# A change to a kernel

A Trainium2 kernel in Tile for eight cores. Each change is traced through the code before it is run; then its result is given, and at the end why.

## The inputs

From the reference program:

~~~python
D_MODEL = 2048
BATCH = 1
SEQ = 256
DEPTH = 1
N_META = 16
MIX_WIDTH = D_MODEL
POOL_WIDTH = MIX_WIDTH // 2
CONV_WIDTH = MIX_WIDTH - POOL_WIDTH
POOL_WINDOWS = (2, 4, 8, 16)
N_POOL_GROUPS = len(POOL_WINDOWS)
POOL_GROUP_DIM = POOL_WIDTH // N_POOL_GROUPS
CONV_HEADS = 8
CONV_KSIZE = 31
IN_WIDTH = POOL_WIDTH + 2 * CONV_WIDTH
PEER_HEADS = 8
PEER_NKEYS = 128
PEER_EXPERTS = PEER_NKEYS * PEER_NKEYS
PEER_QDIM = 256
PEER_HALF = PEER_QDIM // 2
PEER_TOPK = 16
PEER_ROWS = 16
RMS_EPS = 1e-6
LN_EPS = 1e-5
kernel_name = "hymba_pool_conformer_peer_block"
_drawn_inputs = setup_float32
def setup_float32(seed: int = 0) -> dict:
    key = jax.random.key(0)
    ks = jax.random.split(key, 20)
    f32 = jnp.float32
    D, L = D_MODEL, DEPTH
    def nrm(k, shape, scale):
        return jax.random.normal(k, shape, f32) * scale
    return {
        "x": nrm(ks[0], (BATCH, SEQ, D), 1.0),
        "meta_tokens": nrm(ks[1], (N_META, D), 1.0),
        "mix_norm_g": 1.0 + nrm(ks[2], (L, D), 0.02),
        "w_in": nrm(ks[3], (L, D, IN_WIDTH), D ** -0.5),
        "pool_w": nrm(ks[4], (L, N_POOL_GROUPS, POOL_GROUP_DIM, POOL_GROUP_DIM), POOL_GROUP_DIM ** -0.5),
        "pool_scale": 1.0 + nrm(ks[5], (L, POOL_WIDTH), 0.02),
        "conv_dw_w": nrm(ks[6], (L, CONV_KSIZE, CONV_WIDTH), CONV_KSIZE ** -0.5),
        "conv_dw_b": nrm(ks[7], (L, CONV_WIDTH), 0.02),
        "conv_ln_g": 1.0 + nrm(ks[8], (L, CONV_WIDTH), 0.02),
        "conv_ln_b": nrm(ks[9], (L, CONV_WIDTH), 0.02),
        "conv_pw_w": nrm(ks[10], (L, CONV_WIDTH, CONV_WIDTH), CONV_WIDTH ** -0.5),
        "conv_pw_b": nrm(ks[11], (L, CONV_WIDTH), 0.02),
        "w_out": nrm(ks[12], (L, MIX_WIDTH, D), MIX_WIDTH ** -0.5),
        "ffn_norm_g": 1.0 + nrm(ks[13], (L, D), 0.02),
        "peer_wq": nrm(ks[14], (L, D, PEER_HEADS * PEER_QDIM), D ** -0.5),
        "peer_keys": nrm(ks[15], (L, PEER_HEADS, 2, PEER_NKEYS, PEER_HALF), PEER_HALF ** -0.5),
        "peer_down": nrm(ks[16], (L, PEER_EXPERTS, D), D ** -0.5),
        "peer_up": nrm(ks[17], (L, PEER_EXPERTS, D), 0.5),
        "final_norm_g": 1.0 + nrm(ks[18], (D,), 0.02),
    }
def setup_float32(seed=0):
    import zlib
    import numpy as np
    out = dict(_drawn_inputs(seed))
    spreads = {}
    factors = {}
    for name, (base, spread) in spreads.items():
        noise = np.random.default_rng([zlib.crc32(name.encode()), seed]).standard_normal(out[name].shape)
        drawn = base * np.exp(spread * noise) if base else spread * noise
        out[name] = __import__('jax').numpy.asarray(drawn.astype(out[name].dtype))
    for name, factor in factors.items():
        out[name] = (out[name] * factor).astype(out[name].dtype)
    return out
def setup_inputs():
    return {k: jnp.asarray(v).astype(jnp.bfloat16) for k, v in setup_float32(0).items()}
~~~

## The kernel

This version passes the check below. Parts that the changes do not touch are left out, as marked.

~~~python
from contextlib import ExitStack
from concourse import mybir
import concourse.bass as bass
BF = mybir.dt.bfloat16
F32 = mybir.dt.float32
U32 = mybir.dt.uint32
ALU = mybir.AluOpType
AF = mybir.ActivationFunctionType
AX = mybir.AxisListType
X8 = ("core_a", "core_b", "hbm")
RG = [list(range(8))]
P = 128
D = 2048
T = 256
NM = 16
TT = T + NM
RMS_EPS = 1e-6
LN_EPS = 1e-5
NEG = -3.0e38
DEPTH = 3
RING = 6
WQ_AT = (8, 9, 10, 11)
def input_shard_spec():
    return {
        "conv_dw_w": (None, None, X8),
        "conv_dw_b": (None, X8),
        "pool_scale": (None, X8),
        "conv_pw_w": (None, None, X8),
        "conv_pw_b": (None, X8),
        "w_out": (None, None, X8),
        "ffn_norm_g": (None, X8),
        "final_norm_g": (X8,),
        "peer_wq": (None, None, X8),
        "peer_keys": (None, X8, None, None, None),
        "peer_down": (None, X8, None),
        "peer_up": (None, X8, None),
    }
def kernel(tc, ins, outs):
# ... lines 39 to 43 left out
    SYNC = mybir.DependencyInfo(mybir.DependencyClass.Sync, mybir.DependencyReason.DATA)
    chain = []
    class Ordered:
        def __init__(self, eng):
            self.eng = eng
        def __getattr__(self, op):
            f = getattr(self.eng, op)
            def call(*args, **kw):
                return tc.keep_in_program_order(f(*args, **kw))
            return call
    pe, dve, act_, pool, sp = (Ordered(e) for e in (nc.tensor, nc.vector, nc.scalar, nc.gpsimd, nc.sync))
    act_.preload_act_table(AF.Silu)
    def load(dst, src, paced=True):
        i = sp.dma_start(out=dst, in_=src)
        if paced:
            if len(chain) >= DEPTH:
                tc.add_manual_dep(i.ins, chain[-DEPTH].ins.name, SYNC, reason="pace loads")
            chain.append(i)
        return i
    with tc.sbuf_pool(name="persist", bufs=1) as pp:
        def T1(shape, dt, name):
            return pp.tile(shape, dt, name=name)
# ... lines 66 to 73 left out
        V16 = lambda t: t[:].bitcast(BF)
        dT = T1([P, 8, 2048], F32, "dT")
        dTv = dT[:].rearrange("p k e -> p (k e)").bitcast(BF).rearrange("p (k e two) -> p k e two", k=8, two=2)
        gel = [T1([P, 2048], BF, f"gel{a}") for a in range(2)]
        act = [T1([P, 16, P], BF, f"act{a}") for a in range(2)]
        wq = T1([P, 16, 256], BF, "wq")
        keysT = T1([P, 2, P], F32, "keysT")
        h2t = T1([P, 2, 256], F32, "h2t")
        gfin = T1([P, 256], F32, "gfin")
        rs3 = T1([P, 2], F32, "rs3")
        ident = T1([P, P], BF, "ident")
        identf = T1([P, P], F32, "identf")
        onesf = T1([P, P], F32, "onesf")
        onesb = T1([P, 1], BF, "onesb")
# ... lines 88 to 90 left out
        def rsqrt(ap, n):
            pool.tensor_tensor(ap, ap, mhalf[:, 0:n], ALU.pow)
        with tc.collective(replica_groups=RG, sems=16,
                           shared_outs=[t[:] for t in f1 + b1 + f3 + bk]) as cc, ExitStack() as ctx:
            sems = list(cc.sems)
            sent = {}
            def gather(dst, src, k):
                sent[k] = dst, cc.remote_dma_broadcast_einops(dst, src, remote_sem=sems[k], repeat="R p f -> S p R f")
            def scatter(dst, src, k):
                sent[k] = dst, cc.remote_dma_broadcast_einops(dst, src, remote_sem=sems[k],
                                                              rearrange="R p S f -> S p R f")
            def arrive(k):
                dst, n = sent[k]
                cc.wait_inc(sems[k], n, acquire=[dst])
            ptp = ctx.enter_context(tc.psum_pool(name="ptp", bufs=2))
            with tc.psum_pool(name="pfl", bufs=2) as pfl, tc.psum_pool(name="pmm", bufs=4) as pmm:
                ring = []
                wqsrc = ins["peer_wq"][0].rearrange("(r p two) c -> p r (two c)", p=P, two=2)
                dnt = pp.tile([P, RING, 512], F32, name="dnt")
                evac = [0]
                late_loads = []
                def next_piece():
                    n = len(ring)
                    if n == 32:
                        return
                    if n in WQ_AT:
                        q = WQ_AT.index(n)
                        load(wq[:, 4 * q:4 * q + 4].rearrange("p (r two) c -> p r (two c)", two=2),
                             wqsrc[:, 2 * q:2 * q + 2])
                    i, b = n // 2, n % 2
                    load(dnt[:, n % RING, :].bitcast(BF), ins["peer_down"][0, i * P:(i + 1) * P, b * 1024:(b + 1) * 1024])
                    ring.append(n)
                def fill(cnt, engines="DA", defer=False):
                    todo = []
                    for _ in range(cnt):
                        n = evac[0]
                        if n == 32:
                            break
                        evac[0] += 1
                        i, b = n // 2, n % 2
                        t = pfl.tile([P, 512], F32, name="tf")
                        for k in range(4):
                            pe.transpose(t[:, k * P:(k + 1) * P], dnt[:, n % RING, k * P:(k + 1) * P], identf[:])
                        todo.append((t[:].rearrange("p (k e) -> p k e", k=4),
                                     dT[:, b * 4:(b + 1) * 4, i * P:(i + 1) * P], engines[n % len(engines)]))
                        if not defer:
                            drain(todo)
                    return todo
                def drain(todo):
                    while todo:
                        src, dst, eng = todo.pop(0)
                        if eng == "A":
                            act_.copy(dst, src)
                        else:
                            dve.tensor_copy(dst, src)
                        next_piece()
                        if late_loads:
                            late_loads[0](2 if len(ring) < 32 else 4)
                def MM():
                    return pmm.tile([P, 512], F32, name="mm")
                def TP():
                    return ptp.tile([P, 1024], BF, name="tp")
                hg = lambda a, k: V16(f3[a])[:, k // 2, (k % 2) * P:(k % 2 + 1) * P]
                def scores(a):
                    arrive(4 + a)
                    st3 = T1([P, 1], F32, f"st3{a}")
                    dve.tensor_reduce(st3[:], f3[a][:, :, 128:129].rearrange("p r s -> p s r"), AX.X, ALU.add)
                    dve.tensor_scalar(rs3[:, a:a + 1], st3[:], 1.0 / D, RMS_EPS, ALU.mult, ALU.add)
                    rsqrt(rs3[:, a:a + 1], 1)
                    qT = pp.tile([P, 2, P], F32, name="qT")
                    pq = MM()
                    for q in range(2):
                        for k in range(16):
                            pe.matmul(pq[:, q * P:(q + 1) * P], wq[:, k, q * P:(q + 1) * P], hg(a, k),
                                             start=(k == 0), stop=(k == 15))
                    act_.copy(qT[:], pq[:, 0:256].rearrange("p (a b) -> p a b", a=2))
                    s = T1([P, 2, P], F32, f"s{a}")
                    ps = MM()
                    for q in range(2):
                        pe.matmul(ps[:, q * P:(q + 1) * P], qT[:, q, :], keysT[:, q, :], start=True, stop=True)
                    act_.activation(s[:], ps[:, 0:256].rearrange("p (q n) -> p q n", q=2), AF.Copy,
                                         scale=rs3[:, a:a + 1])
                    return s
                def top16(vals, idx, src, tmp):
                    dve.max(out=vals[:, 0:8], in_=src)
                    dve.match_replace(tmp, vals[:, 0:8], src, NEG)
                    dve.max(out=vals[:, 8:16], in_=tmp)
                    dve.max_index(idx[:, 0:8], vals[:, 0:8], src)
                    dve.max_index(idx[:, 8:16], vals[:, 8:16], tmp)
                pack = [T1([P, 3, 16], BF, f"pack{a}") for a in range(2)]
# ... lines 181 to 183 left out
                def lists(a, s):
                    s2 = work[:].rearrange("p (q n) -> p q n", q=2)
                    for q in range(2):
                        top16(v[a][:, q], vi[a][:, q], s[:, q], s2[:, q])
                def route(a):
                    tv = T1([P, 16], F32, f"tv{a}")
                    pos = T1([P, 16], U32, f"pos{a}")
                    cand = pp.tile([P, 256], F32, name="cand")
                    cand2 = work
                    dve.tensor_tensor(cand[:].rearrange("p (i j) -> p i j", i=16),
                                      v[a][:, 0, :].unsqueeze(2).to_broadcast([P, 16, 16]),
                                      v[a][:, 1, :].unsqueeze(1).to_broadcast([P, 16, 16]), ALU.add)
                    top16(tv[:], pos[:], cand[:], cand2[:])
                    nm = T1([P, 1], F32, f"nm{a}")
                    dve.tensor_scalar(nm[:], tv[:, 0:1], -0.5, None, ALU.mult)
                    ex = T1([P, 16], F32, f"ex{a}")
                    act_.activation(ex[:], tv[:], AF.Tanh, scale=0.5, bias=nm[:])
                    den = T1([P, 16], F32, f"den{a}")
                    sm = T1([P, 1], F32, f"sm{a}")
                    vif = T1([P, 2, 16], BF, f"vif{a}")
                    ji = T1([P, 2, 16], U32, f"ji{a}")
                    jf = T1([P, 2, 16], BF, f"jf{a}")
                    eq = work[:].bitcast(BF).rearrange("p (q i j) -> p q i j", q=2, i=16)
                    dve.tensor_copy(vif[:], vi[a][:])
                    dve.tensor_scalar(ji[:, 0, :], pos[:], 4, None, ALU.logical_shift_right)
                    dve.tensor_scalar(ji[:, 1, :], pos[:], 15, None, ALU.bitwise_and)
                    dve.tensor_copy(jf[:], ji[:])
                    for q in range(2):
                        dve.tensor_tensor(eq[:, q], jf[:, q].unsqueeze(2).to_broadcast([P, 16, 16]),
                                          iota[:, 0:16].unsqueeze(1).to_broadcast([P, 16, 16]), ALU.is_equal)
                        dve.tensor_tensor(eq[:, q], eq[:, q],
                                          vif[:, q].unsqueeze(1).to_broadcast([P, 16, 16]), ALU.mult)
                        with nc.allow_low_precision("indices below 128 are exact"):
                            dve.tensor_reduce(pack[a][:, q, :], eq[:, q], AX.X, ALU.add)
                    dve.tensor_scalar(den[:], ex[:], -1.0, 1.0, ALU.mult, ALU.add)
                    dve.reciprocal(den[:], den[:])
                    dve.scalar_tensor_tensor(ex[:], ex[:], 1.0, den[:], ALU.add, ALU.mult, accum_out=sm[:])
                    dve.reciprocal(sm[:], sm[:])
                    dve.tensor_scalar(pack[a][:, 2, :], ex[:], sm[:], None, ALU.mult)
                def send_routes(a):
                    t = TP()
                    pe.transpose(t[0:48, 0:P], pack[a][:].rearrange("p v k -> p (v k)"), ident[:])
                    dve.tensor_copy(pk[a][:], t[0:48, 0:P])
                    n = 0
                    for w in range(3):
                        n += cc.remote_dma_broadcast_einops(bk[a][:, w, :], pk[a][w * 16:(w + 1) * 16, :],
                                                            remote_sem=sems[6 + a], repeat="R k t -> S (R k) t")
                    sent[6 + a] = bk[a][:], n
                GSs = wq[:].rearrange("p (a s h) t -> p a s (h t)", a=2, s=8)
                def gates_mine(a):
                    arrive(6 + a)
                    mine = T1([P, 3, 16], F32, f"mine{a}")
                    dve.tensor_copy(mine[:], bk[a][:, :, bass.ds(pid * 16, 16)])
                    return mine
                def gates(a, mine, t4):
                    GSv = GSs[:, a].rearrange("p s (i t) -> p s i t", t=16)
                    A = pp.tile([P, 4, P], BF, name="A")
                    B = pp.tile([P, 4, P], BF, name="B")
                    pg = MM()
                    for u in range(4):
                        tt = t4 * 4 + u
                        dve.tensor_scalar(A[:, u, :], iota[:], mine[:, 0, tt:tt + 1], mine[:, 2, tt:tt + 1],
                                          ALU.is_equal, ALU.mult)
                        (dve if u < 2 else pool).tensor_scalar(B[:, u, :], iota[:], mine[:, 1, tt:tt + 1], None,
                                                              ALU.is_equal)
                        pe.matmul(pg[:, u * P:(u + 1) * P], B[:, u, :], A[:, u, :], start=True, stop=True)
                    act_.copy(GSv[:, :, :, t4 * 4:(t4 + 1) * 4].rearrange("p s i u -> p u s i"),
                              pg[:].rearrange("p (u s i) -> p u s i", u=4, s=8))
                def send_gates(a):
                    scatter(V16(f1[a])[:, :, 0:256], GSs[:, a], 8 + a)
                def hidden(a, j, part=None):
                    if part != 1:
                        hidden.ph = MM()
                    ph = hidden.ph
                    for k in range(0 if part != 1 else 8, 16 if part != 0 else 8):
                        pe.matmul(ph[:], hg(a, k), dTv[:, k // 2, j * 512:(j + 1) * 512, k % 2], start=(k == 0), stop=(k == 15))
                    if part != 0:
                        act_.activation(gel[a][:, j * 512:(j + 1) * 512], ph[:], AF.Gelu, scale=rs3[:, a:a + 1])
                def gated(a):
                    arrive(8 + a)
                    G = V16(f1[a])[:, :, 0:256].rearrange("p r (i t) -> p i r t", t=16)
# ... lines 265 to 271 left out
                                act[a][:, b * 8 + h * 4:b * 8 + h * 4 + 4].rearrange("p i (r t) -> p i r t", t=16),
                                t[:, h * 512:(h + 1) * 512].rearrange("p (i r t) -> p i r t", i=4, t=16),
                                G[:, b * 8 + h * 4:b * 8 + h * 4 + 4], ALU.mult)
                with tc.sbuf_pool(name="early", bufs=1) as ep:
                    def E1(shape, dt, name):
                        return ep.tile(shape, dt, name=name)
                    junk = E1([P, 256], BF, "junk")
                    dve.memset(junk[:], 0.0)
                    def warm(n):
                        t = MM()
                        for _ in range(n):
                            pe.matmul(t[:, 0:256], junk[:, 0:P], junk[:], start=True, stop=True)
                    warm(15)
                    spare = lambda k: dT[:, k, 1024:2048].bitcast(BF)
                    xt = [spare(a) for a in range(2)]
                    mt = wq[0:NM, 0:8, :].rearrange("p a b -> p (a b)")
                    mt2 = E1([P, 256], BF, "mt2")
                    win = [spare(2 + j).rearrange("p (k c) -> p k c", k=16) for j in range(3)]
                    vr1 = E1([48, P], BF, "vr1")
                    vr2 = E1([22, P], BF, "vr2")
                    vcol = E1([P, 72], F32, "vcol")
                    wsrc = ins["w_in"][0].rearrange("(k p) c -> p k c", p=P)
                    rows = lambda ap, n: ap.rearrange("(a b) -> a b", a=n) if len(ap.shape) == 1 else ap
                    act_.dma_start(out=vr1[0:16, :], in_=rows(ins["mix_norm_g"][0], 16))
                    load(xt[0], ins["x"][0, 0:P, :], False)
                    act_.dma_start(out=vr1[16:47, :], in_=ins["conv_dw_w"][0])
                    act_.dma_start(out=vr1[47:48, :], in_=rows(ins["conv_dw_b"][0], 1))
                    load(mt2[:], ins["meta_tokens"][:, :].flatten().rearrange("(p f) -> p f", p=P), False)
                    load(mt, ins["meta_tokens"][:, :], False)
                    load(win[1], wsrc[:, :, bass.ds(pid * P + 1024, P)], False)
                    load(win[2], wsrc[:, :, bass.ds(pid * P + 2048, P)], False)
                    load(win[0], wsrc[:, :, bass.ds(pid * P, P)], False)
                    load(xt[1], ins["x"][0, P:T, :], False)
                    def small_loads():
                        for r0, n, ap in ((0, 8, ins["conv_ln_g"][0]), (8, 8, ins["conv_ln_b"][0]),
                                          (16, 1, ins["pool_scale"][0]), (17, 1, ins["conv_pw_b"][0]),
                                          (18, 2, ins["ffn_norm_g"][0].rearrange("(p two) -> two p", two=2)), (20, 2, ins["final_norm_g"][:])):
                            pool.dma_start(out=vr2[r0:r0 + n, :], in_=rows(ap, n))
                    pwl = E1([P, 2, P], BF, "pwl")
                    pww = E1([P, 8, P], BF, "pww")
                    xo = E1([P, 2, 256], BF, "xo")
                    wo = E1([P, 16, 256], BF, "wo")
                    keyt = E1([P, 2, P], BF, "keyt")
                    load(pww[:], ins["conv_pw_w"][0].rearrange("(k p) c -> p k c", p=P))
                    load(pwl[:], ins["pool_w"][0, bass.ds(grp, 1), :, bass.ds(half * P, P)]
                         .rearrange("o (j p) c -> p (o j) c", p=P))
                    load(xo[:], ins["x"][0].rearrange("(a p) d -> p a d", p=P)[:, :, bass.ds(pid * 256, 256)])
                    load(keyt[:], ins["peer_keys"][0, 0].rearrange("q n d -> n q d"))
                    wosrc = ins["w_out"][0].rearrange("(k p) c -> p k c", p=P)
                    pool.memset(onesf[:], 1.0)
                    pool.affine_select(out=identf[:], in_=onesf[:], compare_op=ALU.is_equal, fill=0.0, base=0,
                                            pattern=[[-1, P]], channel_multiplier=1)
                    pool.tensor_copy(ident[:], identf[:])
                    pool.memset(onesb[:], 1.0)
                    pool.iota(iota[:], pattern=[[1, P]], base=0, channel_multiplier=0,
                                   allow_small_or_imprecise_dtypes=True)
                    sel8 = E1([P, NM], F32, "sel8")
                    pool.memset(sel8[:], 1.0)
                    pool.affine_select(out=sel8[:], in_=sel8[:], compare_op=ALU.is_ge, fill=0.0, base=0,
                                            pattern=[[-8, NM]], channel_multiplier=1)
                    pool.affine_select(out=sel8[:], in_=sel8[:], compare_op=ALU.is_ge, fill=0.0, base=7,
# ... lines 333 to 341 left out
                    V = lambda c: vcol[:, c:c + 1]
# ... lines 343 to 349 left out
                    def stats(a):
                        if a == 0:
                            act_.activation(gel[1][:, 0:256], mt2[:], AF.Square, accum_out=ssq[:, 2:3])
                            act_.activation(gel[0][:, 0:D], xt[0], AF.Square, accum_out=ssq[:, 0:1])
                            pm_ = MM()
                            pe.matmul(pm_[0:NM, 0:1], sel8[:], ssq[:, 2:3], start=True, stop=True)
                            dve.tensor_scalar(rc[0:NM, 2:3], pm_[0:NM, 0:1], 1.0 / D, RMS_EPS, ALU.mult, ALU.add)
                            dve.tensor_scalar(rc[:, 0:1], ssq[:, 0:1], 1.0 / D, RMS_EPS, ALU.mult, ALU.add)
                            pool.tensor_tensor(rc[:, 0:3:2], rc[:, 0:3:2], mhalf[:, 0:2], ALU.pow)
                        else:
                            act_.activation(gel[0][:, 0:D], xt[1], AF.Square, accum_out=ssq[:, 1:2])
                            dve.tensor_scalar(rc[:, 1:2], ssq[:, 1:2], 1.0 / D, RMS_EPS, ALU.mult, ALU.add)
                            rsqrt(rc[:, 1:2], 1)
                    def spread(a):
                        if a == 0:
                            dve.tensor_scalar(dg[0:NM, 0:NM], identf[0:NM, 0:NM], rc[0:NM, 2:3], None, ALU.mult)
                        c0, c1 = (0, NM + P) if a == 0 else (NM + P, TT)
                        dve.tensor_scalar(dg[:, c1 - P:c1], identf[:], rc[:, a:a + 1], None, ALU.mult)
                        prs = MM()
                        pe.matmul(prs[:, 0:c1 - c0], onesf[:], dg[:, c0:c1], start=True, stop=True)
                        dve.tensor_copy(rstd[:, c0:c1], prs[:, 0:c1 - c0])
                    def transposes(a, between=None):
                        gain = lambda k0, kn, w: vcol[:, k0:k0 + kn].unsqueeze(2).to_broadcast([P, kn, w])
                        for b in range(2):
                            t = TP()
                            for k in range(8):
                                pe.transpose(t[:, k * P:(k + 1) * P], xt[a][:, (b * 8 + k) * P:(b * 8 + k + 1) * P], ident[:])
                            if between:
                                between()
                                between = None
                            if b == 0:
                                dve.tensor_tensor(xT[:, 0:8, NM + a * P:NM + (a + 1) * P],
                                                  t[:].rearrange("p (k t) -> p k t", k=8), gain(0, 8, P), ALU.mult)
                                continue
                            for k in range(8):
                                dst, src = xT[:, 8 + k, NM + a * P:NM + (a + 1) * P], t[:, k * P:(k + 1) * P]
                                if k < 6:
                                    act_.activation(dst, src, AF.Copy, scale=V(8 + k))
                                else:
                                    dve.tensor_scalar(dst, src, V(8 + k), None, ALU.mult)
                        if a == 0:
                            t = TP()
                            for k in range(16):
                                pe.transpose(t[:, k * NM:(k + 1) * NM], mt[:, k * P:(k + 1) * P], ident[0:NM, 0:NM])
                            dve.tensor_tensor(xT[:, :, 0:NM], t[:, 0:16 * NM].rearrange("p (k t) -> p k t", k=16),
                                              gain(0, 16, NM), ALU.mult)
                    for _ in range(RING):
                        next_piece()
                    for q in range(4):
                        load(wo[:, 4 * q:4 * q + 4], wosrc[:, 4 * q:4 * q + 4])
                    diag = E1([P, 31, P], BF, "diag")
                    def taps(eng, k0, k1):
                        for k in range(k0, k1):
                            eng.tensor_scalar(diag[:, k, :], ident[:], V(16 + k), 0.5, ALU.mult, ALU.mult)
                    taps(pool, 0, 14)
                    taps(dve, 14, 18)
                    transposes(0)
                    stats(0)
                    taps(dve, 18, 25)
                    spread(0)
                    small_loads()
                    taps(dve, 25, 31)
                    xgn = E1([P, TT], F32, "xgn")
                    xan = E1([P, TT], F32, "xan")
                    th = E1([P, TT], F32, "th")
                    glu = E1([P, 30 + TT], BF, "glu")
                    xp = E1([P, TT], F32, "xp")
                    S = E1([P, 4, TT], F32, "S")
                    sq = E1([P, T], BF, "sq")
                    pool.memset(glu[:, 0:30], 0.0)
                    def span(a):
                        return (0, NM + P) if a == 0 else (NM + P, TT)
                    def proj(a, j):
                        c0, c1 = span(a)
                        pj = MM()
                        for k in range(16):
                            pe.matmul(pj[:, 0:c1 - c0], win[j][:, k, :], xT[:, k, c0:c1], start=(k == 0), stop=(k == 15))
                        return pj[:, 0:c1 - c0]
                    def gated_unit(a, pa, pg):
                        c0, c1 = span(a)
                        dve.tensor_tensor(xgn[:, c0:c1], pg, rstd[:, c0:c1], ALU.mult)
                        act_.activation(th[:, c0:c1], xgn[:, c0:c1], AF.Tanh, scale=0.5)
                        dve.tensor_tensor(xan[:, c0:c1], pa, rstd[:, c0:c1], ALU.mult)
                        dve.scalar_tensor_tensor(glu[:, 30 + c0:30 + c1], th[:, c0:c1], 1.0, xan[:, c0:c1],
                                                 ALU.add, ALU.mult)
                    def pooled(a, pp_):
                        c0, c1 = span(a)
                        t0 = NM + a * P
                        dve.tensor_tensor(xp[:, c0:c1], pp_, rstd[:, c0:c1], ALU.mult)
                        sh, lo = 1, 0
                        for w in range(4):
                            src = xp[:] if w == 0 else S[:, w - 1, :]
                            lo += sh
                            b0 = max(lo, c0)
                            dve.tensor_tensor(S[:, w, b0:c1], src[:, b0:c1], src[:, b0 - sh:c1 - sh], ALU.add)
                            sh *= 2
                        dve.scalar_tensor_tensor(
                            V16(p1[a])[:, P:2 * P], S[:, bass.ds(grp, 1), t0:t0 + P].rearrange("p o t -> p (o t)"),
                            isel[:], xp[:, t0:t0 + P], ALU.mult, ALU.subtract)
                    def conv(a):
                        t0 = NM + a * P
                        pcv = MM()
                        for k in range(31):
                            pe.matmul(pcv[:, 0:P], diag[:, k, :], glu[:, t0 + k:t0 + k + P],
                                      start=(k == 0), stop=(k == 30))
                        return pcv
                    def send_conv_begin(a, pcv):
                        pv = V16(p1[a])
                        act_.activation(pv[:, 0:P], pcv[:, 0:P], AF.Identity, bias=V(47))
                        act_.activation(sq[:, a * P:(a + 1) * P], pcv[:, 0:P], AF.Square, bias=V(47))
                        def end():
                            pst = MM()
                            pe.matmul(pst[:, 0:1], pv[:, 0:P], onesb[:], start=True, stop=True)
                            pe.matmul(pst[:, 1:2], sq[:, a * P:(a + 1) * P], onesb[:], start=True, stop=True)
                            dve.tensor_copy(p1[a][:, 128:130], pst[:, 0:2])
                            gather(f1[a][:], p1[a][:], a)
                        return end
                    xres = E1([P, 2, T], BF, "xres")
                    def own_vectors():
                        tps = TP()
                        pe.transpose(tps[:, 0:22], vr2[:], ident[0:22, 0:22])
                        dve.tensor_copy(vcol[:, 48:70], tps[:, 0:22])
                        t = TP()
                        for q in range(2):
                            pe.transpose(t[:, q * P:(q + 1) * P], keyt[:, q, :], ident[:])
                        act_.copy(keysT[:], t[:, 0:256].rearrange("p (a b) -> p a b", a=2))
                        t = TP()
                        for dt in range(2):
                            for a in range(2):
                                pe.transpose(t[:, (dt * 2 + a) * P:(dt * 2 + a + 1) * P],
                                                    xo[:, a, dt:256:2], ident[:])
                        dve.tensor_copy(xres[:], t[:, 0:512].rearrange("p (a b) -> p a b", a=2))
                    def mix_stats(a):
                        arrive(a)
                        st = E1([P, 2], F32, f"st{a}")
                        dve.tensor_reduce(st[:], f1[a][:, :, 128:130].rearrange("p r s -> p s r"), AX.X, ALU.add)
                        mu = E1([P, 2], F32, f"mu{a}")
                        m2 = E1([P, 1], F32, f"m2{a}")
                        dve.tensor_scalar(mu[:], st[:], 1.0 / 1024, None, ALU.mult)
                        dve.scalar_tensor_tensor(m2[:], mu[:, 0:1], mu[:, 0:1], mu[:, 1:2], ALU.mult, ALU.subtract)
                        dve.tensor_scalar(mu[:, 1:2], m2[:], -1.0, LN_EPS, ALU.mult, ALU.add)
                        rsqrt(mu[:, 1:2], 1)
                        dg2 = E1([P, 2, P], F32, f"dg2{a}")
                        poolg = E1([P, 2, P], BF, f"poolg{a}")
                        dve.tensor_scalar(dg2[:, 0, :], identf[:], mu[:, 0:1], None, ALU.mult)
                        dve.tensor_copy(poolg[:], V16(f1[a])[:, bass.ds(grp * 2, 2), P:2 * P])
                        dve.tensor_scalar(dg2[:, 1, :], identf[:], mu[:, 1:2], None, ALU.mult)
                        return poolg, dg2
                    def mix_bcast(a, st):
                        poolg, dg2 = st
                        pbc = MM()
                        pe.matmul(pbc[:, 0:256], onesf[:], dg2[:].rearrange("p a b -> p (a b)"), start=True, stop=True)
                        return poolg, pbc
                    def mix_pool(a, st):
                        pya = MM()
                        for j in range(2):
                            pe.matmul(pya[:, 0:P], pwl[:, j, :], st[0][:, j, :], start=(j == 0), stop=(j == 1))
                        act_.activation(p2[a][:, 0:P], pya[:, 0:P], AF.Copy, scale=V(64))
                    def mix_norm(a, st, q):
                        fb = V16(f1[a])
                        lnb = st[1][:, 0:256].rearrange("p (a b) -> p a b", a=2)
                        z = act[a][:].rearrange("p a b -> p (a b)").bitcast(F32).rearrange("p (r t) -> p r t", r=8)
                        cvn = gel[a][:, 0:1024].rearrange("p (r t) -> p r t", r=8)
                        r = slice(4 * q, 4 * q + 4)
                        dve.tensor_tensor(z[:, r], fb[:, r, 0:P], lnb[:, 0:1, :].to_broadcast([P, 4, P]), ALU.subtract)
                        dve.tensor_tensor(z[:, r], z[:, r], lnb[:, 1:2, :].to_broadcast([P, 4, P]), ALU.mult)
                        for rr in range(4 * q, 4 * q + 4):
                            act_.activation(cvn[:, rr], z[:, rr], AF.Silu, scale=V(48 + rr), bias=V(56 + rr))
                        return cvn
                    def mix_out(a, cvn):
                        pyb = MM()
                        for k in range(8):
                            pe.matmul(pyb[:, 0:P], pww[:, k, :], cvn[:, k, :], start=(k == 0), stop=(k == 7))
                        dve.tensor_scalar(p2[a][:, P:2 * P], pyb[:, 0:P], V(65), None, ALU.add)
                        gather(b1[a][:], p2[a][:], 2 + a)
                    xa0 = proj(0, 1)
                    xg0 = proj(0, 2)
                    gated_unit(0, xa0, xg0)
                    xp0 = proj(0, 0)
                    pcv0 = conv(0)
                    pooled(0, xp0)
                    stats(1)
                    spread(1)
                    transposes(1, send_conv_begin(0, pcv0))
                    h2own = E1([P, 2, T], F32, "h2own")
                    sqh = E1([P, 2, T], BF, "sqh")
                    def project(a):
                        arrive(2 + a)
                        cs = slice(a * P, (a + 1) * P)
                        pv = V16(p3[a])
                        ph = MM()
                        for dt in range(2):
                            pe.matmul(ph[:, dt * P:(dt + 1) * P], ident[:], xres[:, dt, cs], start=True, stop=False)
                            for k in range(16):
                                rhs = b1[a][:, k, 0:P] if k < 8 else b1[a][:, k - 8, P:2 * P]
                                pe.matmul(ph[:, dt * P:(dt + 1) * P], wo[:, k, dt:256:2], rhs, start=False, stop=(k == 15))
                        h2 = ph[:, 0:256].rearrange("p (a b) -> p a b", a=2)
                        act_.activation(sqh[:, :, cs], h2, AF.Square)
                        for dt in range(2):
                            dve.tensor_scalar(pv[:, dt * P:(dt + 1) * P], h2[:, dt], V(66 + dt), None, ALU.mult)
                        pst = MM()
                        for dt in range(2):
                            pe.matmul(pst[:, 0:1], sqh[:, dt, cs], onesb[:], start=(dt == 0), stop=(dt == 1))
                        dve.tensor_copy(p3[a][:, 128:129], pst[:, 0:1])
                        gather(f3[a][:], p3[a][:, 0:129], 4 + a)
                        return h2
                    def residual(a, h2):
                        cs = slice(a * P, (a + 1) * P)
                        act_.copy(h2own[:, :, cs], h2)
                        pr = MM()
                        for dt in range(2):
                            pe.transpose(pr[:, dt * P:(dt + 1) * P], h2own[:, dt, cs], identf[:])
                        act_.copy(h2t[:, a, :].rearrange("p (c two) -> p two c", two=2),
                                  pr[:, 0:256].rearrange("p (two c) -> p two c", two=2))
                    own_vectors()
                    xa1 = proj(1, 1)
                    xg1 = proj(1, 2)
                    mix0 = mix_stats(0)
                    gated_unit(1, xa1, xg1)
                    mix0 = mix_bcast(0, mix0)
                    xp1 = proj(1, 0)
                    pcv1 = conv(1)
                    cvn0 = mix_norm(0, mix0, 0)
                    end1 = send_conv_begin(1, pcv1)
                    mix_norm(0, mix0, 1)
                    pooled(1, xp1)
                    end1()
                    mix_pool(0, mix0)
                    todo = fill(2, "DA", True)
                    mix_out(0, cvn0)
                    drain(todo)
                    todo = fill(2, "DA")
                    mix1 = mix_stats(1)
                    h20 = project(0)
                    mix1 = mix_bcast(1, mix1)
                    cvn1 = mix_norm(1, mix1, 0)
                    mix_norm(1, mix1, 1)
                    residual(0, h20)
                    mix_pool(1, mix1)
                    todo = fill(2, "DA", True)
                    mix_out(1, cvn1)
                    drain(todo)
                    act_.preload_act_table(AF.Gelu)
                    fill(4, "DA")
                    dg9 = E1([P, 2, P], F32, "dg9")
                    for dt in range(2):
                        dve.tensor_scalar(dg9[:, dt, :], identf[:], V(68 + dt), None, ALU.mult)
                    pg9 = MM()
                    pe.matmul(pg9[:, 0:256], onesf[:], dg9[:].rearrange("p a b -> p (a b)"), start=True, stop=True)
                    act_.copy(gfin[:], pg9[:, 0:256])
                    fill(4, "DA")
                    s0 = scores(0)
                    lists(0, s0)
                    hidden(0, 0)
                    h21 = project(1)
                    residual(1, h21)
                    route(0)
                    fill(4, "A")
                    hidden(0, 1, 0)
                    send_routes(0)
                    hidden(0, 1, 1)
                    s1 = scores(1)
                with tc.sbuf_pool(name="late", bufs=1, reuse_waits="tile") as lp:
                    def L1(shape, dt, name):
                        return lp.tile(shape, dt, name=name)
                    ups = [L1([P, D], BF, f"up{i}") for i in range(16)]
                    up_pieces = iter([(i, b) for i in range(16) for b in range(2)])
                    def load_ups(n):
                        for _ in range(n):
                            i, b = next(up_pieces, (None, None))
                            if i is not None:
                                load(ups[i][:, b * 1024:(b + 1) * 1024],
                                     ins["peer_up"][0, i * P:(i + 1) * P, b * 1024:(b + 1) * 1024])
                    late_loads.append(load_ups)
                    load_ups(6)
                    lists(1, s1)
                    hidden(1, 0)
                    mine0 = gates_mine(0)
                    gates(0, mine0, 0)
                    fill(2, "A")
                    gates(0, mine0, 1)
                    fill(1, "A")
                    hidden(1, 1, 0)
                    gates(0, mine0, 2)
                    hidden(1, 1, 1)
                    gates(0, mine0, 3)
                    send_gates(0)
                    route(1)
                    fill(4, "A")
                    hidden(0, 2)
                    send_routes(1)
                    hidden(1, 2)
                    fill(3, "A")
                    mine1 = gates_mine(1)
                    gates(1, mine1, 0)
                    fill(2, "A")
                    gates(1, mine1, 1)
                    fill(32, "A")
                    hidden(0, 3, 0)
                    gates(1, mine1, 2)
                    hidden(0, 3, 1)
                    gates(1, mine1, 3)
                    send_gates(1)
                    hidden(1, 3)
                    gated(0)
                    fin = [act[a][:].rearrange("p i t -> p (i t)") for a in range(2)]
            with tc.psum_pool(name="pup", bufs=6, reuse_waits="tile") as pu:
                acc = [[pu.tile([P, 512], F32, name="u", tag="u") for c in range(4)] for a in range(2)]
                def up(a, i0=0, i1=16):
                    for i in range(i0, i1):
                        for c in range(4):
                            pe.matmul(acc[a][c][:], act[a][:, i, :], ups[i][:, c * 512:(c + 1) * 512],
                                      start=(i == 0), stop=(i == 15))
                def partials(a):
                    RS = gel[a][:].rearrange("p (s d) -> p s d", s=8)
                    for c in range(4):
                        if c % 2:
                            act_.copy(gel[a][:, c * 512:(c + 1) * 512], acc[a][c][:])
                        else:
                            dve.tensor_copy(gel[a][:, c * 512:(c + 1) * 512], acc[a][c][:])
                    scatter(b1[a][:], RS, 10 + a)
                def combine(a):
                    arrive(10 + a)
                    psm = pu.tile([P, 512], F32, name="u", tag="u")
                    for r in range(8):
                        pe.matmul(psm[:, 0:256], ident[:], b1[a][:, r, :], start=(r == 0), stop=(r == 7))
                    dve.tensor_tensor(h2t[:, a, :], psm[:, 0:256], h2t[:, a, :], ALU.add)
                    act_.activation(gel[a][:, 0:256], h2t[:, a, :], AF.Square, accum_out=p3[a][:, 128:129])
                    dve.tensor_tensor(V16(p3[a])[:, 0:256], h2t[:, a, :], gfin[:], ALU.mult)
                    gather(f3[a][:], p3[a][:, 0:129], 12 + a)
                def finish(a):
                    arrive(12 + a)
                    st9 = pp.tile([P, 1], F32, name=f"st9{a}")
# ... lines 683 to 705 left out
~~~

## The check

Each version is built for the chip and then run in the instruction-level simulator with its race detector on. The run must end, and the outputs must be finite and agree with the reference within bounds. A version can fail by a data race, a semaphore race, a deadlock, NaN or inf, wrong values, a read of memory that it has not written, or a refusal by the build. The simulator fills memory that was never written with NaN and refuses most reads of bytes that still belong to an earlier tile. Tile gives a tile its slot at its first write; tiles of one tag take their slots in the order in which the code first writes them, while other ready work may be reordered; a deadlock over slots is found when the kernel is built. The race detector takes semaphore waits and drains, with what follows from them, as order. Queue order serves between TensorE's matmuls and transposes, except in the row-tile case below; on another engine it does not order a compute instruction's write after an earlier compute instruction's read, whatever the distance. It also counts as data races, when nothing orders them, two engines on one PSUM bank and 32-partition quadrant, reads included; two matmuls from different row tiles of one tiling mode into one bank and quadrant; and two Pool instructions in which different Q7 cores both read or both write the same 16 partitions, the cores being counted from each operand's start partition. A wait on an engine's compute instruction covers its earlier compute instructions. Most reads of SBUF or PSUM bytes last written under another tensor's name are refused, padding included.

## Change 1, to the kernel above

~~~diff
--- before.py
+++ after.py
@@ -19,7 +19,7 @@
 NEG = -3.0e38
 DEPTH = 3
 RING = 6
-WQ_AT = (8, 9, 10, 11)
+WQ_AT = (7, 8, 9, 10)
 def input_shard_spec():
     return {
         "conv_dw_w": (None, None, X8),
@@ -109,6 +109,11 @@
                 dnt = pp.tile([P, RING, 512], F32, name="dnt")
                 evac = [0]
                 late_loads = []
+                first = []
+                def slot(n):
+                    return first[0][:, n % RING, :] if n < RING or 2 * RING <= n < 3 * RING else dnt[:, n % RING, :]
+                def before(n):
+                    return n - 2 * RING if n < 4 * RING else n - RING
                 def next_piece():
                     n = len(ring)
                     if n == 32:
@@ -118,7 +123,7 @@
                         load(wq[:, 4 * q:4 * q + 4].rearrange("p (r two) c -> p r (two c)", two=2),
                              wqsrc[:, 2 * q:2 * q + 2])
                     i, b = n // 2, n % 2
-                    load(dnt[:, n % RING, :].bitcast(BF), ins["peer_down"][0, i * P:(i + 1) * P, b * 1024:(b + 1) * 1024])
+                    load(slot(n).bitcast(BF), ins["peer_down"][0, i * P:(i + 1) * P, b * 1024:(b + 1) * 1024])
                     ring.append(n)
                 def fill(cnt, engines="DA", defer=False):
                     todo = []
@@ -130,20 +135,21 @@
                         i, b = n // 2, n % 2
                         t = pfl.tile([P, 512], F32, name="tf")
                         for k in range(4):
-                            pe.transpose(t[:, k * P:(k + 1) * P], dnt[:, n % RING, k * P:(k + 1) * P], identf[:])
-                        todo.append((t[:].rearrange("p (k e) -> p k e", k=4),
+                            pe.transpose(t[:, k * P:(k + 1) * P], slot(n)[:, k * P:(k + 1) * P], identf[:])
+                        todo.append((n, t[:].rearrange("p (k e) -> p k e", k=4),
                                      dT[:, b * 4:(b + 1) * 4, i * P:(i + 1) * P], engines[n % len(engines)]))
                         if not defer:
                             drain(todo)
                     return todo
                 def drain(todo):
                     while todo:
-                        src, dst, eng = todo.pop(0)
+                        n, src, dst, eng = todo.pop(0)
                         if eng == "A":
                             act_.copy(dst, src)
                         else:
                             dve.tensor_copy(dst, src)
-                        next_piece()
+                        while len(ring) < 32 and before(len(ring)) <= n:
+                            next_piece()
                         if late_loads:
                             late_loads[0](2 if len(ring) < 32 else 4)
                 def MM():
@@ -284,7 +290,7 @@
                     warm(15)
                     spare = lambda k: dT[:, k, 1024:2048].bitcast(BF)
                     xt = [spare(a) for a in range(2)]
-                    mt = wq[0:NM, 0:8, :].rearrange("p a b -> p (a b)")
+                    mt = dT[0:NM, 5, 1024:2048].bitcast(BF)
                     mt2 = E1([P, 256], BF, "mt2")
                     win = [spare(2 + j).rearrange("p (k c) -> p k c", k=16) for j in range(3)]
                     vr1 = E1([48, P], BF, "vr1")
@@ -393,10 +399,12 @@
                                 pe.transpose(t[:, k * NM:(k + 1) * NM], mt[:, k * P:(k + 1) * P], ident[0:NM, 0:NM])
                             dve.tensor_tensor(xT[:, :, 0:NM], t[:, 0:16 * NM].rearrange("p (k t) -> p k t", k=16),
                                               gain(0, 16, NM), ALU.mult)
-                    for _ in range(RING):
+                    first.append(E1([P, RING, 512], F32, "first"))
+                    for n in range(2 * RING):
                         next_piece()
-                    for q in range(4):
-                        load(wo[:, 4 * q:4 * q + 4], wosrc[:, 4 * q:4 * q + 4])
+                        if n == 3:
+                            for q in range(4):
+                                load(wo[:, 4 * q:4 * q + 4], wosrc[:, 4 * q:4 * q + 4])
                     diag = E1([P, 31, P], BF, "diag")
                     def taps(eng, k0, k1):
                         for k in range(k0, k1):
@@ -405,10 +413,7 @@
                     taps(dve, 14, 18)
                     transposes(0)
                     stats(0)
-                    taps(dve, 18, 25)
-                    spread(0)
-                    small_loads()
-                    taps(dve, 25, 31)
+                    taps(dve, 18, 21)
                     xgn = E1([P, TT], F32, "xgn")
                     xan = E1([P, TT], F32, "xan")
                     th = E1([P, TT], F32, "th")
@@ -523,14 +528,25 @@
                         dve.tensor_scalar(p2[a][:, P:2 * P], pyb[:, 0:P], V(65), None, ALU.add)
                         gather(b1[a][:], p2[a][:], 2 + a)
                     xa0 = proj(0, 1)
+                    warm(5)
+                    spread(0)
+                    taps(dve, 21, 31)
+                    small_loads()
                     xg0 = proj(0, 2)
+                    warm(4)
                     gated_unit(0, xa0, xg0)
                     xp0 = proj(0, 0)
+                    transposes(1)
                     pcv0 = conv(0)
                     pooled(0, xp0)
+                    send_conv_begin(0, pcv0)()
+                    xa1 = proj(1, 1)
+                    xg1 = proj(1, 2)
+                    xp1 = proj(1, 0)
                     stats(1)
+                    own_vectors()
                     spread(1)
-                    transposes(1, send_conv_begin(0, pcv0))
+                    todo = fill(2, "A", True)
                     h2own = E1([P, 2, T], F32, "h2own")
                     sqh = E1([P, 2, T], BF, "sqh")
                     def project(a):
@@ -561,54 +577,49 @@
                             pe.transpose(pr[:, dt * P:(dt + 1) * P], h2own[:, dt, cs], identf[:])
                         act_.copy(h2t[:, a, :].rearrange("p (c two) -> p two c", two=2),
                                   pr[:, 0:256].rearrange("p (two c) -> p two c", two=2))
-                    own_vectors()
-                    xa1 = proj(1, 1)
-                    xg1 = proj(1, 2)
+                    gated_unit(1, xa1, xg1)
+                    drain(todo)
                     mix0 = mix_stats(0)
-                    gated_unit(1, xa1, xg1)
+                    pcv1 = conv(1)
                     mix0 = mix_bcast(0, mix0)
-                    xp1 = proj(1, 0)
-                    pcv1 = conv(1)
                     cvn0 = mix_norm(0, mix0, 0)
                     end1 = send_conv_begin(1, pcv1)
                     mix_norm(0, mix0, 1)
                     pooled(1, xp1)
                     end1()
                     mix_pool(0, mix0)
-                    todo = fill(2, "DA", True)
+                    todo = fill(2, "D", True)
                     mix_out(0, cvn0)
                     drain(todo)
-                    todo = fill(2, "DA")
+                    fill(2, "A")
                     mix1 = mix_stats(1)
-                    h20 = project(0)
                     mix1 = mix_bcast(1, mix1)
                     cvn1 = mix_norm(1, mix1, 0)
                     mix_norm(1, mix1, 1)
+                    mix_pool(1, mix1)
+                    h20 = project(0)
+                    todo = fill(2, "D", True)
+                    mix_out(1, cvn1)
+                    act_.preload_act_table(AF.Gelu)
+                    drain(todo)
                     residual(0, h20)
-                    mix_pool(1, mix1)
-                    todo = fill(2, "DA", True)
-                    mix_out(1, cvn1)
-                    drain(todo)
-                    act_.preload_act_table(AF.Gelu)
-                    fill(4, "DA")
                     dg9 = E1([P, 2, P], F32, "dg9")
                     for dt in range(2):
                         dve.tensor_scalar(dg9[:, dt, :], identf[:], V(68 + dt), None, ALU.mult)
                     pg9 = MM()
                     pe.matmul(pg9[:, 0:256], onesf[:], dg9[:].rearrange("p a b -> p (a b)"), start=True, stop=True)
                     act_.copy(gfin[:], pg9[:, 0:256])
-                    fill(4, "DA")
+                    fill(2, "D")
                     s0 = scores(0)
                     lists(0, s0)
+                    route(0)
                     hidden(0, 0)
+                    fill(6, "A")
                     h21 = project(1)
                     residual(1, h21)
-                    route(0)
+                    hidden(0, 1)
+                    send_routes(0)
                     fill(4, "A")
-                    hidden(0, 1, 0)
-                    send_routes(0)
-                    hidden(0, 1, 1)
-                    s1 = scores(1)
                 with tc.sbuf_pool(name="late", bufs=1, reuse_waits="tile") as lp:
                     def L1(shape, dt, name):
                         return lp.tile(shape, dt, name=name)
@@ -621,7 +632,8 @@
                                 load(ups[i][:, b * 1024:(b + 1) * 1024],
                                      ins["peer_up"][0, i * P:(i + 1) * P, b * 1024:(b + 1) * 1024])
                     late_loads.append(load_ups)
-                    load_ups(6)
+                    load_ups(4)
+                    s1 = scores(1)
                     lists(1, s1)
                     hidden(1, 0)
                     mine0 = gates_mine(0)
~~~

### Trace

1. Hunks in order.
 - `WQ_AT`: the four wq loads move to pieces 7 to 10.
 - `first`, `slot`, `before`: a second six-slot ring. Slots depend on n.
 - `next_piece`, `fill`, `drain`: use `slot(n)`; todo entries carry n; `drain` loads while `before(len(ring)) <= n`.
 - `mt`: moves from wq into dT row 5, columns 1024:2048.
 - Tile `first` [P, 6, 512] F32 (12 KiB per partition) in pool early; 12 opening pieces instead of 6; wo loads after piece 3.
 - `spread(0)`, `small_loads` and taps 21 to 31 move after `proj(0, 1)`; `warm(5)` and `warm(4)` take pmm tiles.
 - `transposes(1)`, the three a=1 projections and `own_vectors` move earlier.
 - The mix, project and fill order is rearranged, with new engine strings.
 - `scores(1)` moves into the late block; `load_ups(6)` becomes 4.

2. Ring slots. Pieces 0–5 use `first`, 6–11 dnt, 12–17 `first`, 18–31 dnt. The earlier holder of n=12 is 0 and of n=18 is 6, both n-12; n=24 follows 18, n-6. `before` gives exactly these. The opening loop makes `len(ring)` 12. Drain of 0: `before(12)=0`, one load, then `before(13)=1` stops. Drain of 6 loads 18; drain of 11 loads 23, ring 24. Drains 12–17: `before(24)=18`, nothing. Drain of 18 loads 24, drain of 25 loads 31. Every load is written after its old holder's transposes, because `fill` writes them before `drain`. Every transpose of n follows its load: 12 at drain 0, 24 at drain 18, 31 at drain 25. Tile tracks the write after read within each tensor. No gap.

3. Is `first` read after pool early closes? Fills in early: 2 (0,1), 2 (2,3), 2 (4,5), 2 (6,7), 2 (8,9), 6 (10–15), 4 (16–19). Piece 17, the last one in `first`, is transposed in the final `fill(4, "A")`, still inside early. The late fills read dnt only. The ups that reuse the bytes wait for tile releases.

4. Late counts. Early ends with drain 19, which leaves ring 26. Late fills: 2 (20,21), 1 (22), 4 (23–26), 3 (27–29), 2 (30,31); `fill(32)` breaks at once. Ups: 4 at the start, 2 on each of drains 20–24 (ring 27 to 31) gives 14, then 4 each from drain 25: 18, 22, 26, 30, 32 by drain 29. All 32 halves are loaded before `up`.

5. Are dT columns ready for `hidden`? j=0 needs pieces 0–7, and `hidden(0, 0)` follows 0–9. j=1 needs 8–15, and `hidden(0, 1)` follows `fill(6, "A")`, ending at 15. j=2 needs up to 23, with 26 done; j=3 needs 31, done. Correct values are available.

6. `mt`. xt uses dT rows 0 and 1, win rows 2 to 4, so row 5 is free. 1024 F32 columns viewed as BF give 2048, matching the [16, 2048] source. It starts at partition 0, as `ident[0:NM, 0:NM]` does. The first fill to overwrite row 5 past column 1024 is n=17, long after the transposes. Same tensor dT, so names and tracked dependencies hold. wq has no earlier occupant now.

7. wq reuse: `gates(0)` writes wq through `GSs`, and `scores(1)` reads wq for `pq`. `s1 = scores(1)` now stands in late, but before `gates(0, mine0, 0)`. The ACT copy is written after the PE reads and tracked. `hidden(1, 0)` needs `rs3[:, 1:2]`, written in `scores(1)` just above it. Closed.

8. pmm has four banks. Number the tiles in writing order: warm 0, pm_ 1, xa0 2, warm 3, prs 4, xg0 5, warm 6, xp0 7, pcv0 8, pst 9, xa1 10, xg1 11, xp1 12, prs 13, pcv1 14, pbc 15, pst 16. Could `warm(4)`, tile 6, meet a live xa0? Even with strict rotation it would wait for `gated_unit(0)` on DVE, which needs xg0, tanh and rstd, none of them behind tile 6 on PE. With a free pool, the two warm and prs banks are free anyway. At `spread(1)` xa1, xg1, xp1 and prs are exactly four. pcv1 needs one free bank: prs is released by the copy into rstd in `spread(1)`, and xa1 and xg1 by `gated_unit(1, xa1, xg1)`, which comes before it too. pst 16 in `end1()` follows `pooled(1, xp1)`. No cycle.

9. Later: `h20` is held across `mix_out(1)` (pyb) and read in `residual(0, h20)` before pr and pg9. pfl: two deferred tiles, and no other `fill` stands between any `fill(..., True)` and its `drain`. With ptp 2, pfl 2, pmm 4 the eight PSUM banks are unchanged.

10. Writers before readers. `small_loads` precedes `own_vectors`, which fills vcol 48–69; the first readers, `mix_norm(0)` (48, 56) and `mix_pool` (64), come later. taps 14–18, 18–21, 21–31 complete diag before `conv(0)`. `spread(0)` precedes `gated_unit(0)`. `spread(1)` precedes `gated_unit(1)`, which precedes `conv(1)`. `pooled(0)` writes p1 before the send; `pooled(1)` precedes `end1()`. xres is written before `project(0)`. `transposes(1)` precedes `proj(1, 1)`. `junk` is already memset. All are in place.

11. Scratch in gel and act: `stats(1)` writes gel[0] before `mix_norm(0)` takes it as cvn; `hidden(0, 0)` overwrites gel[0] after `mix_out(0)` has read it. No conflict beyond tracked order.

12. Cross-core buffers. f1[0] gets k=0, then k=8. A peer scatters 8 after arrival 6, which needs this core's `send_routes(0)`, behind the DVE copy into pk; that covers the earlier DVE reads of f1[0]. b1[a] is rewritten by 10+a after arrival 8+a; `send_gates(a)` follows ACT copies of PE matmuls issued after `project`. f3 reuse at 12+a is in the unchanged tail. Each k keeps its own semaphore and one wait. Every core runs this same order, and each arrival's send stands earlier in the program than the arrival.

13. SP queue. Opening pieces have fresh slots and wait for the load three earlier. Piece 12's load waits for the transposes of piece 0, and wo, keyt and wq are queued ahead of it. The ups loads wait for early tiles whose last accessors stand earlier and need nothing behind them.

14. Space. Lines of persist and early are left out, so the total cannot be formed. A rough reading of persist is about 143 KiB, with early about 50 KiB plus 12, near 205 of the 208 KiB that the Trainium skill's SBUF page gives as usable. The late block holds 64 KiB, more than early's estimate with `first`, and fitted before. No sign of overflow.

15. Weighing. No fault is found. The riskiest new access is the reuse of ring slots across `first` and dnt, closed by `return n - 2 * RING if n < 4 * RING else n - RING`. The remaining doubt is the unseen space and bank pressure in pmm. The forecast is a pass.

Verdict before the run: it passes the check (chance of passing: 82 in 100).

### Result

The version passed the check.

## Why change 1 passed

A near version read memory that it had not written, or went out of bounds:

~~~text
concourse.bass_interp.WorkerFailure: Worker process crashed during simulation: 1 (exit code 1), 2 (exit code 1), 3 (exit code 1), 4 (exit code 1), 5 (exit code 1), 6 (exit code 1), 7 (exit code 1), 8 (exit code 1)
Worker 1 raised RuntimeError: Attempt to read data for sbuf tensor dT_119 (id: 20) accessed memory that's partially uninitialized
(The other workers' errors are in this exception's `raised`, and on stderr.)
~~~

From that version to this one:

~~~diff
--- before.py
+++ after.py
@@ -615,5 +615,5 @@
                     route(0)
                     hidden(0, 0)
-                    fill(5, "A")
+                    fill(6, "A")
                     h21 = project(1)
                     residual(1, h21)
~~~

The place most easily broken is the count of `peer_down` pieces turned into dT columns before `hidden(0, 1)`. That call reads `dTv[:, k // 2, 512:1024, k % 2]` for k 0 to 15, so columns 512:1024 of all eight dT rows. With `i, b = n // 2, n % 2` these are pieces 8 to 15.

Before the call the new order writes `fill(2, "A", True)`, `fill(2, "D", True)`, `fill(2, "A")`, `fill(2, "D", True)`, `fill(2, "D")` and `fill(6, "A")`. That is 2+2+2+2+2+6 = 16 pieces, 0 to 15, and no more. The earlier kernel had 14 pieces, then four more, 18 in all, before its first `hidden(0, 1, 0)`. The margin has gone from two pieces to zero.

In the near version `fill(5, "A")` ends at piece 14. Piece 15 (i = 7, b = 1) fills `dT[:, 4:8, 896:1024]`, and the next `fill(4, "A")` comes only after `hidden(0, 1)`. The `spare` views touch columns 1024:2048 only, so those bytes were never written. The message names dT, "partially uninitialized"; it does not name the reader, which is likely the `hidden(0, 1)` matmul with k = 8, the first to read row 4. The simulator's refusal of unwritten reads comes from the stated check; the piece map comes from the code.

On a chip. No chip run of this version is shown, and a pass in the simulator leaves that open.

The trace in hindsight. The forecast was right. Step 5 decided it: j = 1 needs pieces 8 to 15, and `fill(6, "A")` ends at 15; that is the exact condition the near version breaks. Step 15 called the ring slots the riskiest access, while the near run shows the piece count before `hidden(0, 1)`, which has no spare piece, as the tight place. Step 14 rested on left-out lines and estimates, and parts of step 12 on buffers whose declarations are not printed. The pass settles its two open doubts for the check: the space fits, and the four pmm banks do not deadlock.

To carry over. When a change moves incremental fills past a consumer that reads a whole block, add up the pieces written before each consumer and compare the last piece index with the highest one that it reads.
